# A change to a kernel

A Trainium2 kernel in raw Bass. Each change is traced through the code before it is run; then its result is given, and at the end why.

## The inputs

From the reference program:

~~~python
D_MODEL = 1024
BATCH = 1
SEQ = 512
DEPTH = 1
ATTN_HEADS = 8
HEAD_DIM = 64
ATTN_WIDTH = ATTN_HEADS * HEAD_DIM
ROT_DIM = HEAD_DIM // 4
ROPE_THETA = 500000.0
DILATED_PATTERNS = ((128, 1), (512, 4), (2048, 16))
Q_BLOCK = 128
LRU_WIDTH = D_MODEL - ATTN_WIDTH
LRU_BLOCKS = 8
LRU_BLOCK = LRU_WIDTH // LRU_BLOCKS
CONV_WIDTH = 4
LRU_C = 8.0
IN_WIDTH = 3 * ATTN_WIDTH + 2 * LRU_WIDTH
D_FF = 4 * D_MODEL
EPS = 1e-6
kernel_name = "hymba_style_rglru_dilated_attn_block"
_drawn_inputs = setup_inputs
def setup_inputs(seed: int = 0) -> dict:
    key = jax.random.key(seed)
    ks = jax.random.split(key, 20)
    f32 = jnp.float32
    nrm = lambda k, shape, scale: jax.random.normal(k, shape, f32) * scale
    gain = lambda k, shape: 1.0 + 0.02 * jax.random.normal(k, shape, f32)
    x = jax.random.normal(ks[0], (BATCH, SEQ, D_MODEL), f32)
    u = jax.random.uniform(ks[9], (DEPTH, LRU_WIDTH), f32, 0.9, 0.999)
    a0 = u ** (1.0 / LRU_C)
    lru_lambda = jnp.log(a0) - jnp.log1p(-a0)
    return {
        "x": x,
        "norm1_g": gain(ks[1], (DEPTH, D_MODEL)),
        "w_in": nrm(ks[2], (DEPTH, D_MODEL, IN_WIDTH), D_MODEL ** -0.5),
        "conv_w": nrm(ks[3], (DEPTH, CONV_WIDTH, LRU_WIDTH), CONV_WIDTH ** -0.5),
        "conv_b": nrm(ks[4], (DEPTH, LRU_WIDTH), 0.02),
        "w_rgate": nrm(ks[5], (DEPTH, LRU_BLOCKS, LRU_BLOCK, LRU_BLOCK), LRU_BLOCK ** -0.5),
        "b_rgate": nrm(ks[6], (DEPTH, LRU_BLOCKS, LRU_BLOCK), 0.02),
        "w_igate": nrm(ks[7], (DEPTH, LRU_BLOCKS, LRU_BLOCK, LRU_BLOCK), LRU_BLOCK ** -0.5),
        "b_igate": nrm(ks[8], (DEPTH, LRU_BLOCKS, LRU_BLOCK), 0.02),
        "lru_lambda": lru_lambda,
        "attn_out_g": gain(ks[10], (DEPTH, ATTN_WIDTH)),
        "lru_out_g": gain(ks[11], (DEPTH, LRU_WIDTH)),
        "w_out": nrm(ks[12], (DEPTH, D_MODEL, D_MODEL), D_MODEL ** -0.5),
        "norm2_g": gain(ks[13], (DEPTH, D_MODEL)),
        "w_mlp_up": nrm(ks[14], (DEPTH, D_MODEL, D_FF), D_MODEL ** -0.5),
        "w_mlp_down": nrm(ks[15], (DEPTH, D_FF, D_MODEL), D_FF ** -0.5),
        "final_g": gain(ks[16], (D_MODEL,)),
    }
def setup_inputs(seed=0):
    import zlib
    import numpy as np
    out = dict(_drawn_inputs(seed))
    spreads = {}
    factors = {'b_rgate': 8.0,
     'b_igate': 8.0,
     'attn_out_g': 5.121,
     'lru_out_g': 5.056,
     'norm2_g': 3.597,
     'final_g': 2.856}
    for name, (base, spread) in spreads.items():
        noise = np.random.default_rng([zlib.crc32(name.encode()), seed]).standard_normal(out[name].shape)
        drawn = base * np.exp(spread * noise) if base else spread * noise
        out[name] = __import__('jax').numpy.asarray(drawn.astype(out[name].dtype))
    for name, factor in factors.items():
        out[name] = (out[name] * factor).astype(out[name].dtype)
    return out
~~~

## The kernel

This version passes the check below. Parts that the changes do not touch are left out, as marked.

~~~python
import concourse.bass as bass
from concourse import mybir
from contextlib import ExitStack
SEQ, D_MODEL, D_FF = 512, 1024, 4096
HEADS, HEAD_DIM, ROT = 8, 64, 16
WIDTH = HEADS * HEAD_DIM
CONV_WIDTH = 4
EPS = 1e-6
P = 128
COLS = 512
TILES = SEQ // P
KB = D_MODEL // P
CB = WIDTH // P
UNIT_KB = 2
PANEL_UNITS = KB // UNIT_KB
RAW = 4
RING = 6
MLP_RING = 8
GROUP_FF = 1024
GROUPS = D_FF // GROUP_FF
PARAM_ROWS = CONV_WIDTH * CB + 5 * CB
LAG = 2
MASKED = -1e30
IN_PANELS = [("q", 0), ("xl", 3), ("gl", 4), ("k", 1), ("v", 2)]
IN_UNITS = PANEL_UNITS * len(IN_PANELS)
IN_STEPS = TILES * len(IN_PANELS)
OUT_UNITS = 2 * PANEL_UNITS
MIX_UNITS = IN_UNITS + OUT_UNITS
GROUP_UNITS = 4 * PANEL_UNITS
GROUP_STEPS = 8
ITEMS = HEADS * TILES
TURN2_PAIR = (2, 1, 2, 3)
BANKS = 4
def layer_kernel(nc, x, norm1_g, w_in, conv_w, conv_b, w_rgate, b_rgate, w_igate, b_igate, lru_lambda,
# ... lines 35 to 37 left out
    ALU, ACT, AX = mybir.AluOpType, mybir.ActivationFunctionType, mybir.AxisListType
# ... lines 39 to 43 left out
    with ctx:
        def sb(name, shape, dt=f32, stack=ctx):
            return stack.enter_context(nc.sbuf_tensor(name, shape, dt))
        def sem(name):
            return ctx.enter_context(nc.semaphore(name))
        raw = sb("raw", [P, RAW, UNIT_KB, COLS])
        w_hi = [sb(f"w_hi{s}", [P, UNIT_KB, COLS], f32r) for s in range(RING)]
        w_lo = [sb(f"w_lo{s}", [P, UNIT_KB, COLS], f32r) for s in range(RING)]
        u_hi = sb("u_hi", [P, KB, SEQ], f32r)
        u_lo = sb("u_lo", [P, KB, SEQ], f32r)
# ... lines 54 to 68 left out
        sum_sq = sb("sum_sq", [P, 4, 2 * TILES])
        mean_sq = sb("mean_sq", [P, 5, TILES])
        rstd = sb("rstd", [P, 5, TILES])
        lru_sq = sb("lru_sq", [P, TILES])
        neg_max = sb("neg_max", [P, ITEMS])
        denom = sb("denom", [P, ITEMS])
        inv_denom = sb("inv_denom", [P, ITEMS])
        N1, ATT, N2, FIN, LRU = range(5)
        mixer = ExitStack()
        first = ExitStack()
        gate_in = sb("gate_in", [P, CB, SEQ], stack=first)
        decay_a = sb("decay_a", [P, CB, SEQ], stack=first)
        gelu_g = sb("gelu_g", [P, CB, SEQ], stack=first)
        conv_in = sb("conv_in", [P, CB, SEQ + CONV_WIDTH - 1], stack=first)
        first.close()
        lru_hi = sb("lru_hi", [P, CB, SEQ], f32r, stack=mixer)
        lru_lo = sb("lru_lo", [P, CB, SEQ], f32r, stack=mixer)
        att_hi = sb("att_hi", [P, CB, SEQ], f32r, stack=mixer)
        att_lo = sb("att_lo", [P, CB, SEQ + CONV_WIDTH - 1], f32r, stack=mixer)
        hidden = sb("hidden", [P, CB, SEQ], stack=mixer)
        gate_r = sb("gate_r", [P, CB, SEQ], stack=mixer)
        qT = sb("qT", [P, CB, SEQ], stack=mixer)
        kT = sb("kT", [P, CB, SEQ], stack=mixer)
        att = sb("att", [P, 2, WIDTH], stack=mixer)
        mixer.close()
        mlp = ExitStack()
        f_hi = sb("f_hi", [P, KB, SEQ], f32r, stack=mlp)
        f_lo = sb("f_lo", [P, KB, SEQ], f32r, stack=mlp)
        sb("tail_of_att_lo", [P, CB * (CONV_WIDTH - 1) + 4], stack=mlp)
        w_hi += [sb(f"w_hi{s}", [P, UNIT_KB, COLS], f32r, stack=mlp) for s in range(RING, MLP_RING)]
        w_lo += [sb(f"w_lo{s}", [P, UNIT_KB, COLS], f32r, stack=mlp) for s in range(RING, MLP_RING)]
        normed = sb("normed", [P, 2, D_MODEL], stack=mlp)
        final_gain = sb("final_gain", [P, D_MODEL], stack=mlp)
        relu = sb("relu", [P, 2, SEQ], stack=mlp)
        f_full = sb("f_full", [P, 2, SEQ], stack=mlp)
        ctx.enter_context(mlp)
        values = gate_r
        normed1 = hidden[:, :, :].rearrange("p (b a) s -> p b (a s)", b=2)
        gate_w = prob_t[:, :, :].rearrange("p g (c d) -> p g c d", d=P)
        ps = [ctx.enter_context(nc.psum_tensor(f"ps{2 * n}{2 * n + 1}", [P, 2 * COLS], f32)) for n in range(4)]
        def bank(b, cols=COLS):
            return ps[b // 2][:, (b % 2) * COLS:(b % 2) * COLS + cols]
        x_in = [sem(f"x_in{t}") for t in range(TILES)]
        raw_in = [sem(f"raw_in{s}") for s in range(RAW)]
        gain1_in, gain2_in, final_gain_in = sem("gain1_in"), sem("gain2_in"), sem("final_gain_in")
        tables_in, param_in, gate_w_in = sem("tables_in"), sem("param_in"), sem("gate_w_in")
        out_stored = [sem(f"out_stored{b}") for b in range(2)]
        pool_step, consts_ready, gate_w_clear = sem("pool_step"), sem("consts_ready"), sem("gate_w_clear")
        hi_done, lo_done, unit_used = sem("hi_done"), sem("lo_done"), sem("unit_used")
        step_done, in_evac, out_evac = sem("step_done"), sem("in_evac"), sem("out_evac")
        sq_done, rstd_ready = sem("sq_done"), sem("rstd_ready")
        row_normed, rows_turned = sem("row_normed"), sem("rows_turned")
        u_hi_done, u_ready = sem("u_hi_done"), sem("u_ready")
        dve_step, params_turned, params_ready, decay_ready = sem("dve_step"), sem("params_turned"), sem("params_ready"), sem("decay_ready")
        exp_lam = sem("exp_lam")
        roped, qk_turned, qk_evac = sem("roped"), sem("qk_turned"), sem("qk_evac")
        conv_done, gates_done, sig_done = sem("conv_done"), sem("gates_done"), sem("sig_done")
        a_done, tanh_done, a_sq_done, ix_done = sem("a_done"), sem("tanh_done"), sem("a_sq_done"), sem("ix_done")
        root_arg, root_done, y_done = sem("root_arg"), sem("root_done"), sem("y_done")
        y_sq_done, y_sq_added, lru_hi_done, lru_ready = sem("y_sq_done"), sem("y_sq_added"), sem("lru_hi_done"), sem("lru_ready")
        lru_sum_done, lru_sum_read, lru_rstd = sem("lru_sum_done"), sem("lru_sum_read"), sem("lru_rstd")
        scores_done, max_done, exp_done = sem("scores_done"), sem("max_done"), sem("exp_done")
        prob_turned, even_evac, odd_evac, pv_done = sem("prob_turned"), sem("even_evac"), sem("odd_evac"), sem("pv_done")
        att_out, att_sq, att_gained, att_turned = sem("att_out"), sem("att_sq"), sem("att_gained"), sem("att_turned")
        att_hi_done, att_ready, att_rstd = sem("att_hi_done"), sem("att_ready"), sem("att_rstd")
        sq2_done, rstd2_ready, row2_normed, rows2_turned = sem("sq2_done"), sem("rstd2_ready"), sem("row2_normed"), sem("rows2_turned")
        u2_hi_done, u2_ready = sem("u2_hi_done"), sem("u2_ready")
        up_done, up_free, down_done, down_free = sem("up_done"), sem("up_free"), sem("down_done"), sem("down_free")
        relu_done, squared, f_hi_done, f_ready = sem("relu_done"), sem("squared"), sem("f_hi_done"), sem("f_ready")
        mlp_unit_used = sem("mlp_unit_used")
        sq3_done, rstd3_ready, final_normed = sem("sq3_done"), sem("rstd3_ready"), sem("final_normed")
        def slot_of(n):
            if n < MIX_UNITS:
                return n % RING
            m = (n - MIX_UNITS) % MLP_RING
            return RING + m if m < 2 else (MIX_UNITS + m - MLP_RING) % RING
        def wait_unit_released(eng, n):
            if n < IN_UNITS:
                panel, q = divmod(n, PANEL_UNITS)
                if q == PANEL_UNITS - 1:
                    eng.wait_ge(step_done, TILES * (panel + 1))
                else:
                    eng.wait_ge(unit_used, (PANEL_UNITS - 1) * panel + q + 1)
                return
            used = (PANEL_UNITS - 1) * len(IN_PANELS)
            half, q = divmod(n - IN_UNITS, 2)
            if q == 0:
                eng.wait_ge(unit_used, used + half + 1)
            else:
                eng.wait_ge(step_done, IN_STEPS + (4, 8, 15, 16)[half])
        def wait_split_slot(eng, n):
            if n < MIX_UNITS:
                if n >= RING:
                    wait_unit_released(eng, n - RING)
            elif n < MIX_UNITS + 2:
                eng.wait_ge(pv_done, ITEMS)
            elif n < MIX_UNITS + MLP_RING:
                wait_unit_released(eng, n - MLP_RING)
        def wait_mlp_slot(eng, i, j, q):
            i, j = (i, j - 2) if j >= 2 else (i - 1, j + 2)
            if q < PANEL_UNITS - 1:
                eng.wait_ge(mlp_unit_used, 12 * i + 3 * j + q + 1)
            elif j < 2:
                eng.wait_ge(up_done, 8 * i + 4 * j + 4)
            else:
                eng.wait_ge(down_done, 8 * i + 4 * (j - 2) + 4)
        block = ctx.enter_context(nc.Block())
        @block.sync
        def _(sp):
            def load_x(t):
                sp.dma_start(xs[:, t, :], x[0, t * P:(t + 1) * P, :]).then_inc(x_in[t], 16)
            def load_unit(n, src):
                if n >= RAW:
                    sp.wait_ge(lo_done, n - RAW + 1)
                sp.dma_start(raw[:, n % RAW, :, :], src).then_inc(raw_in[n % RAW], 16)
            def in_unit(n):
                panel, q = divmod(n, PANEL_UNITS)
                c = IN_PANELS[panel][1] * COLS
                load_unit(n, w_in_v[:, UNIT_KB * q:UNIT_KB * (q + 1), c:c + COLS])
            load_x(0)
            in_unit(0)
            in_unit(1)
            load_x(1)
            in_unit(2)
            in_unit(3)
            load_x(2)
            load_x(3)
            row = 0
            for src in (conv_w[0].rearrange("j (c p) -> (j c) p", p=P), conv_b.rearrange("a (c p) -> (a c) p", p=P),
                        lru_lambda.rearrange("a (c p) -> (a c) p", p=P),
                        b_rgate[0].rearrange("(c e) d -> c e d", e=2), b_igate[0].rearrange("(c e) d -> c e d", e=2),
                        lru_out_g.rearrange("a (c p) -> (a c) p", p=P)):
                n = CONV_WIDTH * CB if row == 0 else CB
                dst = param_rows[row:row + n, :]
                if len(src.shape) == 3:
                    dst = dst.rearrange("c (e d) -> c e d", e=2)
                sp.dma_start(dst, src).then_inc(param_in, 16)
                row += n
            for n in range(4, IN_UNITS):
                in_unit(n)
                if n == PANEL_UNITS + 2:
                    sp.wait_ge(row_normed, TILES)
                    sp.dma_start(gain[:, :], norm2_g[0:1, :].to_broadcast([P, D_MODEL])).then_inc(gain2_in, 16)
            for half in range(4):
                rows, hf = divmod(half, 2)
                for q in range(2):
                    kb = CB * (1 - rows) + UNIT_KB * q
                    load_unit(IN_UNITS + 2 * half + q, w_out_v[:, kb:kb + UNIT_KB, hf * COLS:(hf + 1) * COLS])
            def group_unit(i, j, q):
                n = GROUP_UNITS * i + MIX_UNITS + PANEL_UNITS * j + q
                sp.wait_ge(lo_done, n - RAW + 1)
                if j < 2:
                    src = w_up_v[:, UNIT_KB * q:UNIT_KB * (q + 1), bass.ds(i * GROUP_FF + j * COLS, COLS)]
                else:
                    src = w_down_v[:, bass.ds(i * KB + UNIT_KB * q, UNIT_KB), (j - 2) * COLS:(j - 1) * COLS]
                sp.dma_start(raw[:, (MIX_UNITS + PANEL_UNITS * j + q) % RAW, :, :], src)\
                  .then_inc(raw_in[(MIX_UNITS + PANEL_UNITS * j + q) % RAW], 16)
            with sp.Fori(0, GROUPS) as i:
                for j in range(4):
                    for q in range(PANEL_UNITS):
                        group_unit(i, j, q)
            sp.dma_start(final_gain[:, :], final_g.rearrange("(a n) -> a n", a=1).to_broadcast([P, D_MODEL]))\
              .then_inc(final_gain_in, 16)
            for t in range(TILES):
                sp.wait_ge(final_normed, t + 1)
                sp.dma_start(out[0, t * P:(t + 1) * P, :], normed[:, t % 2, :]).then_inc(out_stored[t % 2], 16)
            for b in range(2):
                sp.wait_ge(out_stored[b], 16 * TILES // 2)
        @block.gpsimd
        def _(pool):
            steps = [0]
            def then(ins):
                steps[0] += 1
                ins.then_inc(pool_step, 1)
                pool.wait_ge(pool_step, steps[0])
# ... lines 244 to 250 left out
            def inverse_rms(kind, t, n, total, done):
                width = D_MODEL if kind in (N1, N2, FIN) else WIDTH
                then(pool.tensor_scalar(mean_sq[:, kind, t:t + n], total, 1.0 / width, EPS, ALU.mult, ALU.add))
                pool.tensor_tensor(rstd[:, kind, t:t + n], mean_sq[:, kind, t:t + n], minus_half[:, 0:n], ALU.pow)\
                    .then_inc(done, 1)
            def add_halves(kind, t):
                then(pool.tensor_tensor(sum_sq[:, kind, t:t + 1], sum_sq[:, kind, t:t + 1],
                                        sum_sq[:, kind, TILES + t:TILES + t + 1], ALU.add))
            def rope_tile(r):
# ... lines 260 to 263 left out
                sin = rope[:, t:t + 1, ROT:ROT + half].to_broadcast([P, HEADS, half])
                pool.wait_ge(in_evac, r + 1 if r < TILES else 2 * TILES + r + 1)
                if r == 0:
                    pool.wait_ge(tables_in, 48)
# ... lines 268 to 287 left out
            def attention_tile(t):
                pool.wait_ge(att_sq, t + 1)
                then(pool.tensor_tensor(att[:, 1, :], att[:, 0, :], attn_gain[:, :], ALU.mult))
                pool.tensor_copy(att[:, 1, 0:1], att[:, 1, 0:1]).then_inc(att_gained, 1)
                inverse_rms(ATT, t, 1, sum_sq[:, ATT, t:t + 1], att_rstd)
            def norm2_tile(t):
                pool.wait_ge(sq2_done, 2 * (t + 1))
                add_halves(N2, t)
                inverse_rms(N2, t, 1, sum_sq[:, N2, t:t + 1], rstd2_ready)
# ... lines 297 to 309 left out
        def _(pe):
            def three_passes(dst, a_hi, a_lo, b_hi, b_lo, first, last):
                pe.matmul(dst, a_hi, b_hi, start=first, stop=False)
                pe.matmul(dst, a_hi, b_lo, start=False, stop=False)
                return pe.matmul(dst, a_lo, b_hi, start=False, stop=last)
            def token_major(dst, act_hi, act_lo, kb, t, n, k, first, last):
                s = slot_of(n)
                return three_passes(dst, act_hi[:, kb, t * P:(t + 1) * P], act_lo[:, kb, t * P:(t + 1) * P],
                                    w_hi[s][:, k, :], w_lo[s][:, k, :], first, last)
            def channel_major(dst, kb, m, n, k, first, last):
                s = slot_of(n)
                return three_passes(dst, w_hi[s][:, k, m * P:(m + 1) * P], w_lo[s][:, k, m * P:(m + 1) * P],
                                    u_hi[:, kb, :], u_lo[:, kb, :], first, last)
            def turn_rows2(t):
                pe.wait_ge(row2_normed, t + 1)
                if t == 2:
                    pe.wait_ge(u2_ready, 1)
                turn_rows(normed, TURN2_PAIR[t], t, rows2_turned)
            def turn_rows(src, pair, t, done):
                for kb in range(KB):
                    last = pe.transpose(ps[pair][:, kb * P:(kb + 1) * P], src[:, t % 2, kb * P:(kb + 1) * P], ident[:, :])
                last.then_inc(done, 1)
            def turn_qk(r):
                pe.wait_ge(roped, r + 1)
                if r >= 2:
                    pe.wait_ge(qk_evac, r - 1)
                for c in range(CB):
                    last = pe.transpose(bank(6 + r % 2)[:, c * P:(c + 1) * P], prob[:, r % 3, c * P:(c + 1) * P], ident[:, :])
                last.then_inc(qk_turned, 1)
            def gates(c):
                pe.wait_ge(conv_done, c + 1)
                if c == 0:
                    pe.wait_ge(gate_w_in, 64)
                else:
                    pe.wait_ge(sig_done, 2 * c)
                pe.matmul(bank(2), gate_w[:, 0, c, :], hidden[:, c, :], start=True, stop=True)
                pe.matmul(bank(3), gate_w[:, 1, c, :], hidden[:, c, :], start=True, stop=True).then_inc(gates_done, 1)
            def lru_sums():
                pe.wait_ge(y_sq_added, CB - 1)
                for t in range(TILES):
                    last = pe.matmul(bank(7)[:, t:t + 1], conv_in[:, 0, t * P:(t + 1) * P], ones[:, :], start=True, stop=True)
                last.then_inc(lru_sum_done, 1)
            def scores(i):
                t, h = divmod(i, HEADS)
                e, n = h % 2 * HEAD_DIM, (t + 1) * P
                if h == 0:
                    pe.wait_ge(qk_evac, TILES + t + 1)
                if i >= 2:
                    pe.wait_ge(max_done, i - 1)
                pe.matmul(bank(2 + i % 2, n), qT[e:e + HEAD_DIM, h // 2, t * P:(t + 1) * P],
                          kT[e:e + HEAD_DIM, h // 2, 0:n], start=True, stop=True).then_inc(scores_done, 1)
            def turn_probs(i):
                pe.wait_ge(exp_done, i + 1)
                for kt in range(i // HEADS + 1):
                    last = pe.transpose(bank(4 + i % 2)[:, kt * P:(kt + 1) * P], prob[:, i % 3, kt * P:(kt + 1) * P], ident[:, :])
                last.then_inc(prob_turned, 1)
            def weighted_values(i):
                t, h = divmod(i, HEADS)
                pe.wait_ge(odd_evac if i % 2 else even_evac, i // 2 + 1)
                if i == 0:
                    pe.wait_ge(qk_evac, 2 * TILES)
# ... lines 371 to 382 left out
            def turn_att(t):
                pe.wait_ge(att_gained, t + 1)
                for c in range(CB):
                    last = pe.transpose(bank(6 + t % 2)[:, c * P:(c + 1) * P], att[:, 1, c * P:(c + 1) * P], ident[:, :])
                last.then_inc(att_turned, 1)
            def attention_hook(k):
                if 1 <= k <= ITEMS:
                    scores(k - 1)
                if 3 <= k <= ITEMS + 2:
                    turn_probs(k - 3)
                if 4 <= k <= ITEMS + 3:
                    weighted_values(k - 4)
                if k >= 14 and (k - 14) % HEADS == 0 and (k - 14) // HEADS < TILES:
                    turn_att((k - 14) // HEADS)
            def turn_rows1(t):
                pe.wait_ge(row_normed, t + 1)
                if t >= 2:
                    pe.wait_ge(u_ready, t - 1)
                turn_rows(normed1, 1 + t % 2, t, rows_turned)
            pe.wait_ge(consts_ready, 1)
            turn_rows1(0)
            for panel, (what, _) in enumerate(IN_PANELS):
                for m in range(TILES):
# ... lines 406 to 410 left out
                    for kb in range(KB):
# ... lines 412 to 415 left out
                        if what in ("xl", "gl"):
                            last = channel_major(bank(s % 2), kb, m, n, k, kb == 0, kb == KB - 1)
                        else:
                            last = token_major(bank(s % 2), u_hi, u_lo, kb, m, n, k, kb == 0, kb == KB - 1)
                        if kb == KB - 1:
                            last.then_inc(step_done, 1)
                        elif m == TILES - 1 and k == UNIT_KB - 1:
                            last.then_inc(unit_used, 1)
                        if k == 0:
# ... lines 425 to 447 left out
            for hf in range(2):
                for t in range(TILES):
                    r = TILES * hf + t
                    if r < 2:
                        pe.wait_ge(in_evac, IN_STEPS - 1 + r)
                    else:
                        pe.wait_ge(out_evac, r - 1)
                    if r == 0:
                        pe.wait_ge(lru_ready, CB)
                    for kb in range(CB):
# ... lines 458 to 462 left out
                        if kb == CB - 1:
                            last.then_inc(step_done, 1)
                        elif t == TILES - 1 and k == UNIT_KB - 1:
                            last.then_inc(unit_used, 1)
                        if k:
                            attention_hook(16 + 2 * r + q - LAG)
            for t in range(TILES):
                pe.wait_ge(att_ready, t + 1)
                for hf in range(2):
                    r = 8 + 2 * t + hf
                    pe.wait_ge(out_evac, r - 1)
                    for kb in range(CB):
# ... lines 475 to 479 left out
                        if kb == CB - 1:
                            last.then_inc(step_done, 1)
                        elif t == TILES - 1 and k == UNIT_KB - 1:
                            last.then_inc(unit_used, 1)
                        if k:
# ... lines 485 to 487 left out
            def mlp_panel(i, j):
                for m in range(TILES):
                    step = TILES * (j % 2) + m
                    pe.wait_ge(up_free if j < 2 else down_free, 8 * i + step + 1)
                    dst = bank((0 if j < 2 else BANKS) + step % BANKS)
                    for kb in range(KB):
                        q, k = divmod(kb, UNIT_KB)
                        n = MIX_UNITS + PANEL_UNITS * j + q
                        if m == 0 and k == 0:
                            pe.wait_ge(lo_done, GROUP_UNITS * i + n + 1)
                        if j < 2:
                            last = channel_major(dst, kb, m, n, k, kb == 0, kb == KB - 1)
                        else:
                            if j == 2 and m == 0:
                                pe.wait_ge(f_ready, 8 * i + kb + 1)
                            last = token_major(dst, f_hi, f_lo, kb, m, n, k, kb == 0, kb == KB - 1)
                        if kb == KB - 1:
                            last.then_inc(up_done if j < 2 else down_done, 1)
                        elif m == TILES - 1 and k == UNIT_KB - 1:
                            last.then_inc(mlp_unit_used, 1)
            half = SEQ // 2
            for hf in range(2):
                pe.wait_ge(u2_ready, 2 * (hf + 1))
                for m in range(TILES):
                    if hf == 0 and m < 2:
                        pe.wait_ge(out_evac, 15 + m)
                    for kb in range(KB):
                        q, k = divmod(kb, UNIT_KB)
                        n = MIX_UNITS + q
                        if hf == 0 and m == 0 and k == 0:
                            pe.wait_ge(lo_done, n + 1)
# ... lines 519 to 523 left out
                        if hf == 1 and kb == KB - 1:
                            last.then_inc(up_done, 1)
                        elif hf == 1 and m == TILES - 1 and k == UNIT_KB - 1:
                            last.then_inc(mlp_unit_used, 1)
                        if hf == 0 and m in (0, 2) and kb == 3:
# ... lines 529 to 538 left out
        def _(act):
            act.dma_start(gain[:, :], norm1_g[0:1, :].to_broadcast([P, D_MODEL])).then_inc(gain1_in, 16)
            def split_hi(n):
                act.wait_ge(raw_in[n % RAW], 16 * (n // RAW + 1))
                wait_split_slot(act, n)
                act.activation(w_hi[slot_of(n)][:, :, :], raw[:, n % RAW, :, :], ACT.Copy).then_inc(hi_done, 1)
            def row_sum1(t):
                act.wait_ge(x_in[t], 16)
                if t:
                    act.wait_ge(sq_done, t)
                act.activation(gate_r[:, 0:2, :].rearrange("p a s -> p (a s)"), xs[:, t, :], ACT.Square,
                               accum_out=sum_sq[:, N1, t:t + 1]).then_inc(sq_done, 1)
            def u_hi_tile(t, turned, done):
                act.wait_ge(turned, t + 1)
                pair = 1 + t % 2 if done is u_hi_done else TURN2_PAIR[t]
                act.activation(u_hi[:, :, t * P:(t + 1) * P], ps[pair][:, :].rearrange("p (k s) -> p k s", s=P),
                               ACT.Copy).then_inc(done, 1)
            def evacuate(s):
# ... lines 557 to 559 left out
                if what in ("q", "k"):
                    r = m if what == "q" else TILES + m
                    if r >= 3:
                        act.wait_ge(qk_turned, r - 2)
                    dst = prob[:, r % 3, :]
                elif what == "xl":
                    if m == 0:
                        act.wait_ge(consts_ready, 1)
                    dst = conv_in[:, m, CONV_WIDTH - 1:]
                elif what == "gl":
                    dst = gelu_g[:, m, :]
                else:
                    if m == 0:
                        act.wait_ge(root_arg, CB)
                    dst = values[:, m, :]
                act.activation(dst, bank(s % 2), ACT.Gelu_apprx_tanh if what == "gl" else ACT.Copy).then_inc(in_evac, 1)
            def sigmoids(c):
                act.wait_ge(gates_done, c + 1)
                if c == 0:
                    act.wait_ge(params_ready, 1)
                act.activation(gate_r[:, c, :], bank(2), ACT.Sigmoid, bias=params[:, 24 + c:25 + c]).then_inc(sig_done, 1)
                act.activation(gate_in[:, c, :], bank(3), ACT.Sigmoid, bias=params[:, 28 + c:29 + c]).then_inc(sig_done, 1)
            def decays(c):
                act.wait_ge(sig_done, 2 * c + 2)
                act.activation(decay_a[:, c, :], gate_r[:, c, :], ACT.Exp, scale=decay[:, 0, c:c + 1]).then_inc(a_done, 1)
                act.activation(gate_r[:, c, :], gate_r[:, c, :], ACT.Tanh, scale=decay[:, 1, c:c + 1]).then_inc(tanh_done, 1)
            def roots(c):
                act.wait_ge(root_arg, c + 1)
                act.activation(conv_in[:, c, 0:SEQ], conv_in[:, c, 0:SEQ], ACT.Sqrt).then_inc(root_done, 1)
            def lru_output(c):
                act.wait_ge(y_done, c + 1)
                act.activation(conv_in[:, c, 0:SEQ], hidden[:, c, :], ACT.Square).then_inc(y_sq_done, 1)
            def lru_output_hi(c):
                act.wait_ge(y_done, CB)
                act.activation(lru_hi[:, c, :], hidden[:, c, :], ACT.Copy, scale=params[:, 32 + c:33 + c]).then_inc(lru_hi_done, 1)
            def exponentials(i):
                n = (i // HEADS + 1) * P
                act.wait_ge(max_done, i + 1)
                act.activation(prob[:, i % 3, 0:n], prob[:, i % 3, 0:n], ACT.Exp, bias=neg_max[:, i:i + 1], scale=-1.0,
                               accum_out=denom[:, i:i + 1]).then_inc(exp_done, 1)
            def attention_hook(k):
                if 1 <= k <= ITEMS:
                    exponentials(k - 1)
                i = k - 3
                if 0 <= i < ITEMS and i % 2 == 0:
                    n = (i // HEADS + 1) * P
                    act.wait_ge(prob_turned, i + 1)
                    if i >= 2:
                        act.wait_ge(pv_done, i - 1)
                    act.activation(prob_t[:, 0, 0:n], bank(4, n), ACT.Copy).then_inc(even_evac, 1)
                if k >= 12 and (k - 12) % HEADS == 0 and (k - 12) // HEADS < TILES:
                    t = (k - 12) // HEADS
                    act.wait_ge(att_out, t + 1)
                    if t:
                        act.wait_ge(att_turned, t)
                    act.activation(att[:, 1, :], att[:, 0, :], ACT.Square, accum_out=sum_sq[:, ATT, t:t + 1]).then_inc(att_sq, 1)
                if k >= 15 and (k - 15) % HEADS == 0 and (k - 15) // HEADS < TILES:
                    t = (k - 15) // HEADS
                    act.wait_ge(att_turned, t + 1)
                    act.activation(att_hi[:, :, t * P:(t + 1) * P], bank(6 + t % 2).rearrange("p (c s) -> p c s", s=P),
                                   ACT.Copy).then_inc(att_hi_done, 1)
            def row_sum2(t, hf):
                act.wait_ge(out_evac, 8 + 2 * t + hf + 1)
                if t:
                    act.wait_ge(sq2_done, 2 * t + hf - 1)
                act.activation(prob_t[:, hf, :], xs[:, t, hf * COLS:(hf + 1) * COLS], ACT.Square,
                               accum_out=sum_sq[:, N2, TILES * hf + t:TILES * hf + t + 1]).then_inc(sq2_done, 1)
            row_sum1(0)
            split_hi(0)
            u_hi_tile(0, rows_turned, u_hi_done)
            split_hi(1)
            row_sum1(1)
            split_hi(2)
            split_hi(3)
            u_hi_tile(1, rows_turned, u_hi_done)
            row_sum1(2)
            row_sum1(3)
            for s in range(IN_STEPS):
                panel, m = divmod(s, TILES)
                n = PANEL_UNITS * (panel + 1)
                if m == 0 and s not in (12, 16):
                    split_hi(n)
                if m == 1 and s != 17:
                    split_hi(n + 1)
                if m == 3 and s != 19:
                    split_hi(n + 2)
                    if s != 15:
                        split_hi(n + 3)
                if s == 8:
                    sigmoids(3)
                if panel == 4:
                    for q in range(4):
                        if m == 1:
                            lru_output_hi(q)
                        if m == 0 and q == 2 or m == 2 and q == 0:
                            split_hi(n + m // 2)
                        attention_hook(4 * m + q - LAG)
                if s in (1, 2):
                    u_hi_tile(s + 1, rows_turned, u_hi_done)
                evacuate(s)
                if s == 2:
                    act.wait_ge(params_ready, 1)
                    act.activation(small[:, 0, :], params[:, 20:24], ACT.Abs).then_inc(exp_lam, 1)
                    act.wait_ge(exp_lam, 1)
                    act.activation(small[:, 1, :], small[:, 0, :], ACT.Exp, scale=-1.0).then_inc(exp_lam, 1)
                if 5 <= s <= 7:
                    sigmoids(s - 5)
                if s == 11:
                    act.wait_ge(decay_ready, 1)
                    for c in range(CB):
                        decays(c)
                if s == 12:
                    split_hi(n)
                if s == 13:
                    for c in range(CB):
                        roots(c)
                if s == 15:
                    split_hi(n + 3)
                if s in (14, 15):
                    lru_output(2 * s - 28)
                    lru_output(2 * s - 27)
            for r in range(8):
                attention_hook(16 + 2 * r - LAG)
                if r in (0, 1, 2, 3, 5, 6):
                    split_hi(IN_UNITS + 2 + min(r, 4) + (r == 6))
                attention_hook(17 + 2 * r - LAG)
            for r in range(8):
                attention_hook(32 + 2 * r - LAG)
                attention_hook(33 + 2 * r - LAG)
                if r == 1:
                    act.wait_ge(pv_done, ITEMS)
                if r % 2 and r < 7:
                    row_sum2(r // 2, 0)
                    row_sum2(r // 2, 1)
                if r in (5, 6):
                    u_hi_tile(r - 5, rows2_turned, u2_hi_done)
                if 3 <= r < 7:
                    split_hi(MIX_UNITS + r - 3)
            row_sum2(3, 0)
            u_hi_tile(2, rows2_turned, u2_hi_done)
            row_sum2(3, 1)
            split_hi(MIX_UNITS + PANEL_UNITS)
            u_hi_tile(3, rows2_turned, u2_hi_done)
            split_hi(MIX_UNITS + PANEL_UNITS + 1)
            act.sem_inc(up_free, BANKS)
            def split_hi_mlp(i, j, q):
                n = MIX_UNITS + PANEL_UNITS * j + q
                act.wait_ge(raw_in[n % RAW], (16 * GROUP_UNITS // RAW) * i + 16 * (n // RAW + 1))
                wait_mlp_slot(act, i, j, q)
                act.activation(w_hi[slot_of(n)][:, :, :], raw[:, n % RAW, :, :], ACT.Copy).then_inc(hi_done, 1)
            def activate(i, u):
                act.wait_ge(up_done, 8 * i + u + 1)
                if not (isinstance(i, int) and 8 * i + u - 1 <= 0):
                    act.wait_ge(squared, 8 * i + u - 1)
                act.activation(relu[:, u % 2, :], bank(u % BANKS), ACT.Relu).then_inc(up_free, 1)
                act.wait_ge(up_free, 8 * i + u + 1 + BANKS)
                act.activation(f_hi[:, u, :], relu[:, u % 2, :], ACT.Square).then_inc(f_hi_done, 1)
            def to_up1(i, first):
                for m in range(TILES):
                    if first:
                        if m >= 2:
                            split_hi(MIX_UNITS + PANEL_UNITS + m)
                    else:
                        split_hi_mlp(i, 1, m)
                    activate(i, m)
            def to_down(i):
                for m in range(TILES):
                    split_hi_mlp(i, 2, m)
                    activate(i, TILES + m)
                for m in range(TILES):
                    split_hi_mlp(i, 3, m)
            to_up1(0, True)
            with act.Fori(0, GROUPS - 1) as i:
                to_down(i)
                for m in range(TILES):
                    split_hi_mlp(i + 1, 0, m)
                to_up1(i + 1, False)
            to_down(GROUPS - 1)
            for hf in range(2):
                for t in range(TILES):
                    act.wait_ge(down_free, BANKS + 8 * (GROUPS - 1) + TILES * hf + t + 1)
                    if TILES * hf + t >= 2:
                        act.wait_ge(sq3_done, TILES * hf + t - 1)
                    else:
                        act.wait_ge(sq2_done, 2 * TILES)
                    act.activation(prob_t[:, t % 2, :], xs[:, t, hf * COLS:(hf + 1) * COLS], ACT.Square,
                                   accum_out=sum_sq[:, FIN, TILES * hf + t:TILES * hf + t + 1]).then_inc(sq3_done, 1)
        @block.vector
        def _(dve):
            steps = [0]
            def then(ins):
                steps[0] += 1
                ins.then_inc(dve_step, 1)
                dve.wait_ge(dve_step, steps[0])
            def split_lo(n):
                dve.wait_ge(hi_done, n + 1)
                s = slot_of(n)
                dve.tensor_tensor(w_lo[s][:, :, :], raw[:, n % RAW, :, :], w_hi[s][:, :, :].bitcast(f32), ALU.subtract)\
                   .then_inc(lo_done, 1)
            def norm_rows(kind, t, dst, ready, done, free=None):
                dve.wait_ge(ready, t + 1)
                if free is not None and t >= 2:
                    dve.wait_ge(free, t - 1)
                dve.scalar_tensor_tensor(dst[:, t % 2, :], xs[:, t, :], rstd[:, kind, t:t + 1], gain[:, :],
                                         ALU.mult, ALU.mult).then_inc(done, 1)
            def u_lo_tile(t, hi, done):
                dve.wait_ge(hi, t + 1)
                pair = 1 + t % 2 if done is u_ready else TURN2_PAIR[t]
                dve.tensor_tensor(u_lo[:, :, t * P:(t + 1) * P], ps[pair][:, :].rearrange("p (k s) -> p k s", s=P),
                                  u_hi[:, :, t * P:(t + 1) * P].bitcast(f32), ALU.subtract).then_inc(done, 1)
            def softplus():
                lam, e, z, z2, poly, rl = params[:, 20:24], small[:, 1, :], small[:, 2, :], small[:, 3, :], small[:, 4, :], small[:, 5, :]
                then(dve.tensor_scalar(z, e, 2.0, None, ALU.add))
# ... lines 773 to 784 left out
            def evacuate_qk(r):
                dve.wait_ge(qk_turned, r + 1)
                t = r % TILES
                dst = qT if r < TILES else kT
                dve.tensor_copy(dst[:, :, t * P:(t + 1) * P], bank(6 + r % 2).rearrange("p (c s) -> p c s", s=P)).then_inc(qk_evac, 1)
            def conv(c):
# ... lines 791 to 799 left out
            def root_argument(c):
                dve.wait_ge(a_done, c + 1)
                dve.tensor_tensor(conv_in[:, c, 0:SEQ], decay_a[:, c, :], decay_a[:, c, :], ALU.mult).then_inc(a_sq_done, 1)
                dve.wait_ge(a_sq_done, c + 1)
                dve.wait_ge(tanh_done, c + 1)
                dve.scalar_tensor_tensor(conv_in[:, c, 0:SEQ], conv_in[:, c, 0:SEQ], 1.0, gate_r[:, c, :], ALU.add, ALU.mult)\
                   .then_inc(root_arg, 1)
            def gated_input(c):
                dve.wait_ge(sig_done, 2 * c + 2)
                dve.tensor_tensor(gate_in[:, c, :], gate_in[:, c, :], hidden[:, c, :], ALU.mult).then_inc(ix_done, 1)
            def recurrence(c):
                dve.wait_ge(root_done, c + 1)
                dve.wait_ge(ix_done, c + 1)
                then(dve.tensor_tensor(gate_in[:, c, :], gate_in[:, c, :], conv_in[:, c, 0:SEQ], ALU.mult))
                then(dve.tensor_tensor_scan(hidden[:, c, :], decay_a[:, c, :], gate_in[:, c, :], 0.0, ALU.mult, ALU.add))
                dve.tensor_tensor(hidden[:, c, :], hidden[:, c, :], gelu_g[:, c, :], ALU.mult).then_inc(y_done, 1)
            def add_squares(c):
                dve.wait_ge(y_sq_done, c + 1)
                if c > 1:
                    dve.wait_ge(y_sq_added, c - 1)
                dve.tensor_tensor(conv_in[:, 0, 0:SEQ], conv_in[:, 0, 0:SEQ], conv_in[:, c, 0:SEQ], ALU.add)\
                   .then_inc(y_sq_added, 1)
            def lru_output_lo(c):
                dve.wait_ge(lru_hi_done, c + 1)
                dve.scalar_tensor_tensor(lru_lo[:, c, :], hidden[:, c, :], params[:, 32 + c:33 + c],
                                         lru_hi[:, c, :].bitcast(f32), ALU.mult, ALU.subtract).then_inc(lru_ready, 1)
            def attention_hook(k):
                if k >= 12 and (k - 12) % HEADS == 0 and (k - 12) // HEADS < TILES:
                    t = (k - 12) // HEADS
                    dve.wait_ge(pv_done, HEADS * (t + 1))
                    if t:
                        dve.wait_ge(att_gained, t)
                    then(dve.reciprocal(inv_denom[:, HEADS * t:HEADS * (t + 1)], denom[:, HEADS * t:HEADS * (t + 1)]))
                    dve.tensor_tensor(att[:, 0, :].rearrange("p (h d) -> p h d", d=HEAD_DIM),
                                      bank(6 + t % 2).rearrange("p (h d) -> p h d", d=HEAD_DIM),
                                      inv_denom[:, HEADS * t:HEADS * (t + 1)].unsqueeze(2).to_broadcast([P, HEADS, HEAD_DIM]),
                                      ALU.mult).then_inc(att_out, 1)
                if 1 <= k <= ITEMS:
                    i = k - 1
                    t = i // HEADS
                    n = (t + 1) * P
                    dve.wait_ge(scores_done, i + 1)
                    if i == 0:
                        dve.wait_ge(tables_in, 48)
                    if i >= 3:
                        dve.wait_ge(prob_turned, i - 2)
                    dve.tensor_tensor_reduce(out=prob[:, i % 3, 0:n], in0=bank(2 + i % 2, n), in1=bias8[:, SEQ - n:SEQ],
                                             scale=-1.0 / HEAD_DIM ** 0.5, scalar=3e38, op0=ALU.add, op1=ALU.min,
                                             accum_out=neg_max[:, i:i + 1]).then_inc(max_done, 1)
                i = k - 3
                if 0 <= i < ITEMS and i % 2:
                    n = (i // HEADS + 1) * P
                    dve.wait_ge(prob_turned, i + 1)
                    if i >= 2:
                        dve.wait_ge(pv_done, i - 1)
                    dve.tensor_copy(prob_t[:, 1, 0:n], bank(5, n)).then_inc(odd_evac, 1)
                if k >= 15 and (k - 15) % HEADS == 0 and (k - 15) // HEADS < TILES:
                    t = (k - 15) // HEADS
                    dve.wait_ge(att_hi_done, t + 1)
                    dve.tensor_tensor(att_lo[:, :, t * P:(t + 1) * P], bank(6 + t % 2).rearrange("p (c s) -> p c s", s=P),
                                      att_hi[:, :, t * P:(t + 1) * P].bitcast(f32), ALU.subtract).then_inc(att_ready, 1)
            def add_output(r):
                if r < 8:
                    hf, t = divmod(r, TILES)
                    scale = rstd[:, LRU, t:t + 1]
                    if r == 0:
                        dve.wait_ge(lru_rstd, 1)
                else:
                    t, hf = divmod(r - 8, 2)
                    scale = rstd[:, ATT, t:t + 1]
# ... lines 870 to 874 left out
            norm_rows(N1, 0, normed1, rstd_ready, row_normed)
            split_lo(0)
            u_lo_tile(0, u_hi_done, u_ready)
            split_lo(1)
            norm_rows(N1, 1, normed1, rstd_ready, row_normed)
            split_lo(2)
            split_lo(3)
            u_lo_tile(1, u_hi_done, u_ready)
            norm_rows(N1, 2, normed1, rstd_ready, row_normed, rows_turned)
            norm_rows(N1, 3, normed1, rstd_ready, row_normed, rows_turned)
            for s in range(IN_STEPS):
                panel, m = divmod(s, TILES)
                n = PANEL_UNITS * (panel + 1)
                if s == 7:
                    evacuate_qk(3)
                if s in (7, 8):
                    conv(s - 5)
                if s in (1, 2):
                    u_lo_tile(s + 1, u_hi_done, u_ready)
                if m == 0 and s != 16:
                    split_lo(n)
                if m == 1 and s != 17:
                    split_lo(n + 1)
                if m == 3 and s != 19:
                    split_lo(n + 2)
                    split_lo(n + 3)
                if s == 1:
                    dve.wait_ge(params_turned, 1)
                    dve.tensor_copy(params[:, :], bank(7)[:, 0:PARAM_ROWS]).then_inc(params_ready, 1)
                if s == 3:
                    dve.wait_ge(exp_lam, 2)
                    softplus()
                if 4 <= s <= 6:
                    evacuate_qk(m)
                if s in (5, 6):
                    conv(s - 5)
                if panel == 2:
                    gated_input(m)
                if panel == 3 and m >= 1:
                    evacuate_qk(TILES + m - 1)
                if s == 12:
                    for c in range(CB):
                        root_argument(c)
                if s in (14, 15):
                    recurrence(2 * s - 28)
                    recurrence(2 * s - 27)
                if panel == 4:
                    if m == 0:
                        evacuate_qk(2 * TILES - 1)
                    for q in range(4):
                        if m == 0 and q == 2 or m == 2 and q == 0:
                            split_lo(n + m // 2)
                        if m == 2:
                            lru_output_lo(q)
                        attention_hook(4 * m + q - LAG)
                        if m == 0 and q:
                            add_squares(q)
                    if m == 1:
                        dve.wait_ge(lru_sum_done, 1)
                        dve.tensor_copy(lru_sq[:, :], bank(7)[:, 0:TILES]).then_inc(lru_sum_read, 1)
            for r in range(8):
                attention_hook(16 + 2 * r - LAG)
                if r in (0, 1, 2, 3, 5, 6):
                    split_lo(IN_UNITS + 2 + min(r, 4) + (r == 6))
                attention_hook(17 + 2 * r - LAG)
                add_output(r)
            for r in range(8):
                attention_hook(32 + 2 * r - LAG)
                attention_hook(33 + 2 * r - LAG)
                if r == 6:
                    norm_rows(N2, 2, normed, rstd2_ready, row2_normed, rows2_turned)
                add_output(8 + r)
                if r == 3:
                    dve.wait_ge(gain2_in, 16)
                if r in (3, 4):
                    norm_rows(N2, r - 3, normed, rstd2_ready, row2_normed)
                if r in (5, 6):
                    u_lo_tile(r - 5, u2_hi_done, u2_ready)
                if 3 <= r < 7:
                    split_lo(MIX_UNITS + r - 3)
            u_lo_tile(2, u2_hi_done, u2_ready)
            norm_rows(N2, 3, normed, rstd2_ready, row2_normed, rows2_turned)
            split_lo(MIX_UNITS + PANEL_UNITS)
            u_lo_tile(3, u2_hi_done, u2_ready)
            split_lo(MIX_UNITS + PANEL_UNITS + 1)
            dve.sem_inc(down_free, BANKS)
            def split_lo_mlp(i, j, q):
                n = MIX_UNITS + PANEL_UNITS * j + q
                dve.wait_ge(hi_done, GROUP_UNITS * i + n + 1)
                s = slot_of(n)
                dve.tensor_tensor(w_lo[s][:, :, :], raw[:, n % RAW, :, :], w_hi[s][:, :, :].bitcast(f32), ALU.subtract)\
                   .then_inc(lo_done, 1)
            def square(i, u):
                dve.wait_ge(up_free, 8 * i + u + 1 + BANKS)
                dve.tensor_tensor(f_full[:, u % 2, :], relu[:, u % 2, :], relu[:, u % 2, :], ALU.mult).then_inc(squared, 1)
                dve.wait_ge(squared, 8 * i + u + 1)
                dve.wait_ge(f_hi_done, 8 * i + u + 1)
                dve.tensor_tensor(f_lo[:, u, :], f_full[:, u % 2, :], f_hi[:, u, :].bitcast(f32), ALU.subtract).then_inc(f_ready, 1)
            def add_down(i, d):
                hf, t = divmod(d, TILES)
                dve.wait_ge(down_done, 8 * i + d + 1)
                part = xs[:, t, hf * COLS:(hf + 1) * COLS]
                dve.tensor_tensor(part, bank(BANKS + d % BANKS), part, ALU.add).then_inc(down_free, 1)
            def to_up1(i, first):
                for m in range(TILES):
                    if first:
                        if m >= 2:
                            split_lo(MIX_UNITS + PANEL_UNITS + m)
                    else:
                        split_lo_mlp(i, 1, m)
                    square(i, m)
            def to_down(i):
                for m in range(TILES):
                    split_lo_mlp(i, 2, m)
                    square(i, TILES + m)
                for m in range(TILES):
                    split_lo_mlp(i, 3, m)
                    add_down(i, m)
            to_up1(0, True)
            with dve.Fori(0, GROUPS - 1) as i:
                to_down(i)
                for m in range(TILES):
                    split_lo_mlp(i + 1, 0, m)
                    add_down(i, TILES + m)
                to_up1(i + 1, False)
            to_down(GROUPS - 1)
            dve.wait_ge(final_gain_in, 16)
            for t in range(TILES):
                add_down(GROUPS - 1, TILES + t)
                dve.wait_ge(rstd3_ready, t + 1)
                if t >= 2:
                    dve.wait_ge(out_stored[t % 2], 16)
                dve.scalar_tensor_tensor(normed[:, t % 2, :], xs[:, t, :], rstd[:, FIN, t:t + 1], final_gain[:, :],
                                         ALU.mult, ALU.mult).then_inc(final_normed, 1)
_INS = ["x", "norm1_g", "w_in", "conv_w", "conv_b", "w_rgate", "b_rgate", "w_igate", "b_igate", "lru_lambda",
        "attn_out_g", "lru_out_g", "w_out", "norm2_g", "w_mlp_up", "w_mlp_down", "final_g"]
def kernel(**inputs):
    import numpy as np
    import concourse.bacc as bacc
    from concourse.bass_utils import run_bass_kernel_spmd as run
    back = np.arange(P)[:, None] + (SEQ - P) - np.arange(SEQ)[None, :]
    count = sum(((back >= 0) & (back <= w) & (back % d == 0)).astype(np.float64) for w, d in ((128, 1), (512, 4), (2048, 16)))
    bias8 = np.where(count > 0, np.log(np.maximum(count, 1.0)) * HEAD_DIM ** 0.5, MASKED).astype(np.float32)
    inv_freq = np.float32(500000.0) ** (-np.arange(0, ROT, 2, dtype=np.float32) / np.float32(ROT))
    angle = np.arange(SEQ, dtype=np.float32)[:, None] * inv_freq[None, :].astype(np.float32)
    cos, sin = np.cos(angle), np.sin(angle)
    rope = np.concatenate([cos, cos, sin, sin], axis=1).astype(np.float32)
    nc = bacc.Bacc("TRN2", target_bir_lowering=False, num_devices=1)
    arrays = {f"in_{n}_dram": np.ascontiguousarray(inputs[n]) for n in _INS}
    arrays["pattern_bias_dram"], arrays["rope_dram"] = bias8, rope
    args = [nc.dram_tensor(n, a.shape, mybir.dt.from_np(a.dtype), kind="ExternalInput").ap() for n, a in arrays.items()]
    args.append(nc.dram_tensor("out_0_dram", (1, SEQ, D_MODEL), mybir.dt.float32, kind="ExternalOutput").ap())
    layer_kernel(nc, *args)
    return run(nc, [arrays], core_ids=[0]).results[0]["out_0_dram"]
~~~

## The check

Each version is built for the chip and then run in the instruction-level simulator with its race detector on. The run must end, and the outputs must be finite and agree with the reference within bounds. A version can fail by a data race, a semaphore race, a deadlock, NaN or inf, wrong values, a read of memory that it has not written, or a refusal by the build. The simulator fills memory that was never written with NaN and refuses most reads of bytes that still belong to an earlier tile. The race detector takes semaphore waits and drains, with what follows from them, as order. Queue order serves between TensorE's matmuls and transposes, except in the row-tile case below; on another engine it does not order a compute instruction's write after an earlier compute instruction's read, whatever the distance. It also counts as data races, when nothing orders them, two engines on one PSUM bank and 32-partition quadrant, reads included; two matmuls from different row tiles of one tiling mode into one bank and quadrant; and two Pool instructions in which different Q7 cores both read or both write the same 16 partitions, the cores being counted from each operand's start partition. A wait on an engine's compute instruction covers its earlier compute instructions. Most reads of SBUF or PSUM bytes last written under another tensor's name are refused, padding included.

## Change 1, to the kernel above

~~~diff
--- before.py
+++ after.py
@@ -141,7 +141,7 @@
             if n < MIX_UNITS:
                 return n % RING
             m = (n - MIX_UNITS) % MLP_RING
-            return RING + m if m < 2 else (MIX_UNITS + m - MLP_RING) % RING
+            return (MIX_UNITS + m) % RING if m < 2 else m + 4 if m < 4 else m - 4
         def wait_unit_released(eng, n):
             if n < IN_UNITS:
                 panel, q = divmod(n, PANEL_UNITS)
@@ -160,10 +160,10 @@
             if n < MIX_UNITS:
                 if n >= RING:
                     wait_unit_released(eng, n - RING)
-            elif n < MIX_UNITS + 2:
+            elif n in (MIX_UNITS + 2, MIX_UNITS + 3):
                 eng.wait_ge(pv_done, ITEMS)
             elif n < MIX_UNITS + MLP_RING:
-                wait_unit_released(eng, n - MLP_RING)
+                wait_unit_released(eng, n - RING if n < MIX_UNITS + 2 else n - MLP_RING)
         def wait_mlp_slot(eng, i, j, q):
             i, j = (i, j - 2) if j >= 2 else (i - 1, j + 2)
             if q < PANEL_UNITS - 1:
@@ -693,8 +693,8 @@
                     row_sum2(r // 2, 1)
                 if r in (5, 6):
                     u_hi_tile(r - 5, rows2_turned, u2_hi_done)
-                if 3 <= r < 7:
-                    split_hi(MIX_UNITS + r - 3)
+                if r in (0, 1, 3, 4):
+                    split_hi(MIX_UNITS + (0, 1, 0, 2, 3)[r])
             row_sum2(3, 0)
             u_hi_tile(2, rows2_turned, u2_hi_done)
             row_sum2(3, 1)
@@ -950,8 +950,8 @@
                     norm_rows(N2, r - 3, normed, rstd2_ready, row2_normed)
                 if r in (5, 6):
                     u_lo_tile(r - 5, u2_hi_done, u2_ready)
-                if 3 <= r < 7:
-                    split_lo(MIX_UNITS + r - 3)
+                if r in (0, 1, 3, 4):
+                    split_lo(MIX_UNITS + (0, 1, 0, 2, 3)[r])
             u_lo_tile(2, u2_hi_done, u2_ready)
             norm_rows(N2, 3, normed, rstd2_ready, row2_normed, rows2_turned)
             split_lo(MIX_UNITS + PANEL_UNITS)
~~~

### Trace

**Step 1. The diff, hunk by hunk.**
- `slot_of`: remaps the eight MLP ring positions onto `w_hi`/`w_lo` slots.
- `wait_split_slot`: the `pv_done` wait moves from units 28, 29 to units 30, 31. Units 28, 29 now wait for the release of `n - RING`.
- ACT second output loop: `split_hi` of units 28..31 moves from r = 3, 4, 5, 6 to r = 0, 1, 3, 4. This touches `raw`, `w_hi`, `raw_in`, `hi_done`.
- DVE second output loop: the same move for `split_lo`. This touches `raw`, `w_lo`, `hi_done`, `lo_done`.

**Step 2. Constants and slots.** IN_UNITS = 20, MIX_UNITS = 28, RING = 6, MLP_RING = 8, RAW = 4, ITEMS = 32, LAG = 2. The old map for m = 0..7 is 6, 7, 4, 5, 0, 1, 2, 3. The new map is 28 % 6 = 4, 29 % 6 = 5, then 2 + 4 = 6, 3 + 4 = 7, then 0, 1, 2, 3. It is still a permutation with period 8. Unit 43 has m = 15 % 8 = 7, slot 3. Writers and the printed readers all go through `slot_of`, and `wait_mlp_slot` relies only on the period (panel j against j ± 2), so it stays right.

**Step 3. Do the release waits match the new occupants?** Mixer units 22..27 sit in slots 4, 5, 0, 1, 2, 3.
- Unit 28 (slot 4) waits for unit 22: `divmod(2, 2)` gives half 1, q 0, so `unit_used` >= 15 + 1 + 1 = 17. PE gives the 17th increment at hf = 1, t = 3, kb = 1, after its last read of unit 22.
- Unit 29 (slot 5) waits for unit 23: `step_done` >= 20 + 8 = 28, the end of step r = 7.
- Units 32..35 wait for 24..27 in slots 0..3, as before the change.

No overwrite of a live weight here. `w_lo` is covered too, since DVE waits for `hi_done`, which ACT raises only after its own release wait.

**Step 4. Slots 6 and 7, which alias mixer tensors.** Before, they were first filled at r = 3 and 4 on ACT and DVE, behind `pv_done` >= 32. Units 30 and 31 now fill them at r = 3 and 4 behind the same wait. The program position of those writes is unchanged, so the mixer tensors beneath them meet the same order.

**Step 5. Raw ring.** The load of unit 28 waits for `lo_done` >= 25, and of unit 29 for 26. ACT waits `raw_in[0]` >= 128 and `raw_in[1]` >= 128. Units 24 and 25 are split in the first loop at r = 2 and 3, so both loads can be issued. The load of unit 32 into raw slot 0 needs `lo_done` >= 29, which follows both reads of unit 28. The order of increments of `hi_done` and `lo_done` stays 28, 29, 30, 31. This is clean.

**Step 6. Can unit 28 be split at r = 0?** ACT at r = 0 runs hooks 30 and 31, then `split_hi(28)`. Its `unit_used` wait is met by PE in step r = 7, before PE's hook 28. ACT's hook 31 already needs scores(30), issued later by PE than that. DVE at r = 0 runs hooks 30 and 31, `add_output(8)`, then `split_lo(28)`, which waits for `hi_done` >= 29. ACT has no `pv_done` >= 32 wait ahead of that increment. Nothing in the printed lines closes a cycle at r = 0.

**Step 7. Can unit 29 be split at r = 1?** ACT's order at r = 1:
- `attention_hook(32)`, `attention_hook(33)`
- `act.wait_ge(pv_done, ITEMS)`, that is 32
- `row_sum2(0, 0)`, `row_sum2(0, 1)`, needing `out_evac` 9 and 10
- `split_hi(29)`, giving the 30th increment of `hi_done`

DVE's order at r = 1:
- `attention_hook(32)`, `attention_hook(33)`
- `add_output(9)`
- `split_lo(29)`, beginning `dve.wait_ge(hi_done, 30)`

The `out_evac` need is harmless, as `add_output(9)` stands before `split_lo(29)`. The open question is who supplies `pv_done` = 32.

**Step 8. Following `pv_done`.** `weighted_values(i)` on PE begins with `pe.wait_ge(odd_evac if i % 2 else even_evac, i // 2 + 1)`. For i = 31 this is `odd_evac` >= 16. Its increment lines are left out. The count is still one per item: DVE waits `pv_done` >= `HEADS * (t + 1)` before it reads a finished attention tile, and 32 is the number of items. So 32 needs item 31.

`odd_evac` is raised only by DVE, in `attention_hook(k)` with i = k - 3 odd: i = 1, 3, ..., 31, sixteen in all. The sixteenth is i = 31, k = 34.

DVE's hook calls in the second loop are `32 + 2 * r - LAG` and `33 + 2 * r - LAG`:
- r = 0: k = 30, 31
- r = 1: k = 32, 33
- r = 2: k = 34, 35

Hook 34 therefore stands at r = 2, after `split_lo(29)` at r = 1.

**Step 9. The cycle.**
- DVE at `split_lo(29)` waits for `hi_done` >= 30.
- ACT has not reached `split_hi(29)`, being held at `pv_done` >= 32.
- PE cannot run `weighted_values(31)` before `odd_evac` >= 16.
- DVE raises `odd_evac` to 16 only in hook 34, behind its own blocked wait.

Could another increment satisfy `hi_done` >= 30? Units 0..28 give 29, and every split comes from ACT in order, so no. Could DVE pass its wait? Its instruction stream is in order, and the wait blocks all that follows. The left-out lines of `add_output` cannot help, since they add no `odd_evac` for item 31: the prob_turned source for that item is evacuated in hook 34.

**Step 10. Why the placement mattered before.** Unit 28 was first split at r = 3. DVE then went through r = 1 and 2, hook 34 included, without any wait on ACT's work past `pv_done`. PE could reach item 31 and release ACT. Placing a split at r = 1 removes that slack. At r = 0, ACT's split precedes the `pv_done` wait, so only unit 29 is caught.

**Step 11. Remaining places.** Units 30 and 31 at r = 3 and 4 come after hook 34, so they alone would close no such cycle. PE's `lo_done` waits for the MLP lie far behind the stop. No shape or allocation changes, so the build has nothing new to refuse on those grounds.

**Step 12. Forecast.** Slot mapping, releases and aliasing hold. The fault is the ACT, PE, DVE cycle over `hi_done` 30, `pv_done` 32 and `odd_evac` 16. It depends on program order alone and occurs on every schedule, before any output is stored. The expected result is a deadlock.

Verdict before the run: it deadlocks (chance of passing: 2 in 100).

### Result

The version deadlocked.

~~~text
DeadlockException: Deadlock detected!
simulate(): machine quiescent with 53 timeline(s) still parked — deadlock:
  core 0 I-1558: parked on SemWait { wait: SyncWait { sync_type: semaphore, id: 161, ant_name: Some("odd_evac"), wait_mode: sem_ge_imm, wait_value: Some(16), wait_reg: None }, receive_overhead_ns: 29 }
  core 0 I-3018: parked on SemWait { wait: SyncWait { sync_type: semaphore, id: 162, ant_name: Some("pv_done"), wait_mode: sem_ge_imm, wait_value: Some(32), wait_reg: None }, receive_overhead_ns: 4 }
  core 0 I-3760: parked on SemWait { wait: SyncWait { sync_type: semaphore, id: 119, ant_name: Some("hi_done"), wait_mode: sem_ge_imm, wait_valu
~~~

## Trying a fix

Step 9 found this cycle: `odd_evac` 16 is parked at I-1558, `pv_done` 32 at I-3018 and `hi_done` at I-3760, where the message is cut. A repair must raise the 30th `hi_done` before ACT's `pv_done` wait; this keeps unit 29 at r = 1.

~~~diff
--- before.py
+++ after.py
@@ -688,4 +688,5 @@
                 attention_hook(33 + 2 * r - LAG)
                 if r == 1:
+                    split_hi(MIX_UNITS + 1)
                     act.wait_ge(pv_done, ITEMS)
                 if r % 2 and r < 7:
@@ -694,5 +695,5 @@
                 if r in (5, 6):
                     u_hi_tile(r - 5, rows2_turned, u2_hi_done)
-                if r in (0, 1, 3, 4):
+                if r in (0, 3, 4):
                     split_hi(MIX_UNITS + (0, 1, 0, 2, 3)[r])
             row_sum2(3, 0)
~~~

ACT now issues `split_hi(29)` after hook 33, which needs only `prob_turned` 31 and `pv_done` 29, both reachable without DVE hook 34. DVE can pass `split_lo(29)`, reach hook 34 and free item 31. The split order stays 28 to 31, and slot 5 still waits for `step_done` 28. The `prob_t` writes of `row_sum2` stay behind `pv_done` 32. The remaining risk is a race that the deadlock hid, or a wait among left-out lines; both look small. Chance of passing: 92 in 100.

The patched version passed the check.

The run confirms the forecast: with `split_hi(29)` ahead of ACT's `pv_done` wait, the check ends without a deadlock or a hidden race; it was not run on a chip. The patch cures the fault and keeps the change whole, unit 29 at r = 1 included. In the text of the try, "must raise" is too strong: splitting unit 29 at r = 2 on both engines, after hook 34, would also break the cycle.

## Why change 1 failed

The deciding rule comes from the code: each engine's stream stops at its wait, so an increment placed behind a wait cannot help to satisfy it. The `pv_done` wait also stands in the passing kernel. There the first MLP split came at r = 3, after DVE's hook 34. A chip would hang too: the debugging page of the Trainium skill lists unsatisfiable semaphore waits as a hang cause. Not run there.

The trace in hindsight. The forecast reached the real cause. Steps 7 to 9 decided it. The release numbers of step 3 hold as well: 15 + 1 + 1 = 17 and 20 + 8 = 28. Step 8 inferred the `pv_done` increment, whose line is left out, from `HEADS * (t + 1)`; the parked wait at 32 agrees with it. Step 9's statement on `add_output` also touches left-out lines, and the parked `odd_evac` 16 settles it. The patched version keeps the new slot map and release waits, which supports steps 2 to 5.

To carry over. When an increment and the wait that needs it are moved in two engine streams, check which waits stand before the increment on its engine, and whether anything that those waits need, directly or through a third engine, is issued on the waiting engine only after its own wait.
